# Two-layer modulated transformer with attention, retention and convolutional feed-forward

A Trainium2 kernel in Tile, and a series of changes to it. Each change is traced through the code, then its result is given.

The kernel runs 256 tokens, 128 context and 128 sample, through two layers of attention heads, retention heads and a gated convolutional feed-forward. `build_work` cuts the tiles of `w_in`, `w_out`, `w_up` and `w_down` into 768 pieces of eight; each piece is split on ScalarE and VectorE into `hi` and `lo` parts and multiplied on TensorE in three passes that accumulate in PSUM. Raw weights arrive by sync-queue DMA through `RAWB` slots that `pump` and `done` manage. Modulation vectors come partly from TensorE (`emit_mod`, `emit_modq`) and partly from VectorE dots (`emit_dot`) that `plan` spreads over the pieces. Attention, retention and table work runs as generators in `side`, one step or two per piece, and tile dependences over tagged slots order the engines.

## The inputs

The reference program's inputs, by name, type and shape:

~~~text
x_prompt: float32 [1, 128, 2048]
x_sample: float32 [1, 128, 2048]
cache_k: float32 [1, 2, 2, 128, 128]
cache_v: float32 [1, 2, 2, 128, 128]
state_ret: float32 [1, 2, 2, 8, 128, 128]
c: float32 [1, 2048]
c_ctx: float32 [2048]
w_mod: float32 [2, 2048, 12288]
b_mod: float32 [2, 12288]
w_in: float32 [2, 2048, 5632]
w_out: float32 [2, 2048, 2048]
ret_log_decay: float32 [2, 2, 8]
ret_gn: float32 [2, 1024]
att_sink: float32 [2, 8]
w_up: float32 [2, 2048, 11264]
conv_w: float32 [2, 3, 11264]
conv_b: float32 [2, 11264]
w_down: float32 [2, 5632, 2048]
final_gain: float32 [2048]
~~~

## The kernel

This version passes the check below.

~~~python
from collections import deque
from contextlib import ExitStack
import concourse.bass as bass
import concourse.tile as tile
from concourse import mybir
from concourse._compat import with_exitstack
F32 = mybir.dt.float32
F32R = mybir.dt.float32r
BF16 = mybir.dt.bfloat16
AF = mybir.ActivationFunctionType
ALU = mybir.AluOpType
AX = mybir.AxisListType
P = 128
D = 2048
KC = D // P
DEPTH = 2
NH = 8
FF = 5632
FC = FF // P
EPS = 1e-6
SCALE = 128 ** -0.5
PIECE = 8
UNIT = 16
LOOK = 3
RAWB = 5
THIRDS = ((0, 16), (16, 16), (32, 12))
_C = {}
_n = 0
for _name, _w in (("ident", 128), ("bmod", DEPTH * 96), ("perm", 128), ("cos", 128), ("sin", 128), ("diff", 128),
                  ("idx", 4), ("convw", DEPTH * 3 * 2 * FC),
                  ("convb", DEPTH * 2 * FC), ("gn", DEPTH * NH), ("gain", KC), ("sink", DEPTH * NH),
                  ("lgd", DEPTH * 2 * NH)):
    _C[_name] = (_n, _w)
    _n += _w
NCST = _n
WIDE = 8
WNAME = {"kv": "w_in", "q": "w_in", "ret": "w_in", "out": "w_out", "up": "w_up", "down": "w_down"}
def build_work():
    groups, items = [], []
    def add(kind, l, ns, kcs, **kw):
        groups.append(dict(kind=kind, l=l, ns=ns, kcs=kcs, key=f"{WNAME[kind]}{l}", parts=1, **kw))
        return len(groups) - 1
    def item(gi, kcs, part=0, major=0):
        order = [(i, kc) for kc in kcs[:major] for i in range(4)]
        order += [(i, kc) for i in range(4) for kc in kcs[major:]]
        items.append(dict(g=gi, order=order, part=part))
    def duo(ga, gb):
        order = [(i, kc) for kc in full[:12] for i in range(8)]
        order += [(i + k, kc) for i in range(0, 8, 2) for k in range(2) for kc in full[12:]]
        items.append(dict(g=ga, gb=gb, order=order, part=0))
    full = list(range(KC))
    mix = list(range(8, 16)) + list(range(8))
    for l in range(DEPTH):
        heads = [add("kv", l, [40, 41, 42, 43], full)]
        heads += [add("q", l, [32 + 4 * g + i for i in range(4)], full, g=g) for g in range(2)]
        heads += [add("ret", l, [h, 8 + h, 16 + h, 24 + h], full, h=h) for h in range(NH)]
        if l == 0:
            for q in range(3):
                for gi in heads[:WIDE]:
                    groups[gi]["parts"] = 4
                    item(gi, full[4 * q:4 * q + 4], q)
            for i in (0, 1, 2, 8, 3, 4, 9, 5, 6, 7, 10):
                item(heads[i], full[12:] if i < WIDE else full, 3 if i < WIDE else 0)
        else:
            duo(heads[0], heads[1])
            for gi in heads[2:]:
                item(gi, full)
        for j in range(4):
            item(add("out", l, [4 * j + i for i in range(4)], mix), mix, major=12 if j == 0 else 0)
        for t, (c0, nc_) in enumerate(THIRDS):
            for c in range(c0, c0 + nc_, 2):
                gi = add("up", l, [c, FC + c, c + 1, FC + c + 1], full, c=c, c0=c0)
                if c == 2:
                    duo(gi - 1, gi)
                elif c > 2:
                    item(gi, full)
            kcs = list(range(nc_))
            for j in range(4):
                gi = add("down", l, [4 * j + i for i in range(4)], kcs, c0=c0, last=t == len(THIRDS) - 1)
                item(gi, kcs, major=nc_ - 4 if j == 0 else 0)
    pieces, units, length = [], [], {}
    for it in items:
        g = groups[it["g"]]
        key = g["key"]
        for a in range(0, len(it["order"]), PIECE):
            if not units or units[-1]["key"] != key or units[-1]["n"] == UNIT:
                if units:
                    pieces[-1]["lastp"] = True
                units.append(dict(key=key, n=0, off=length.get(key, 0), tiles=[]))
            u = units[-1]
            tiles = it["order"][a:a + PIECE]
            pieces.append(dict(u=len(units) - 1, a=u["n"], it=it, first=a == 0, tiles=tiles, lastp=False))
            base = g.get("c0", 0) if g["kind"] == "down" else 0
            ns = g["ns"] + (groups[it["gb"]]["ns"] if "gb" in it else [])
            u["tiles"] += [(base + kc, ns[n]) for n, kc in tiles]
            u["n"] += PIECE
            length[key] = length.get(key, 0) + PIECE
    pieces[-1]["lastp"] = True
    return groups, items, pieces, units, length
MU = KC * KC // UNIT
PESEQ = [(0, 2), (0, 3)]
QSTART = [(0, 1 - i // 2, b) for b in range(4) for i in (0, 2)]
QMID = [(0, 4, 0), (1, 2, 1), (1, 2, 2), (1, 2, 3)]
QNORM = {("up", 0): (0, 5, 0), ("kv", 1): (1, 2, 0), ("up", 1): (1, 5, 0)}
QSEQ = QSTART + QMID + list(QNORM.values())
DVESEQ = [(l, v, u) for l, v, n in ((0, 4, 4), (0, 5, 4), (1, 1, 0), (1, 0, 0), (1, 4, 0), (1, 3, 0), (1, 5, 4))
          for u in range(n, KC)]
DSHARE = {"kv": 0.38, "q": 0.38, "ret": 0.38, "out": 0.42, "up": 0.36, "down": 0.42}
@with_exitstack
def body(ctx: ExitStack, tc: tile.TileContext, io):
    nc = tc.nc
    groups, items, pieces, units, _ = build_work()
    events = []
    mods = [("mod", (l, v, u)) for l, v in PESEQ for u in range(MU)]
    mods += [("modq", (*q, h)) for q in QMID for h in range(MU // 4)]
    dots = [(*d, k) for d in DVESEQ for k in range(2)]
    issued = [0, 0]
    gstart = {}
    for j, p in enumerate(pieces):
        g = groups[p["it"]["g"]]
        gstart.setdefault((g["kind"], g["l"]), j)
    def mod_event():
        if issued[0] < len(mods):
            events.append(mods[issued[0]])
            issued[0] += 1
    def dot_event():
        if issued[1] < len(dots):
            l, v, u, k = dots[issued[1]]
            events.append(("dot", (l, v, u, k)))
            if (u, k) == (KC - 1, 1):
                events.append(("dend", (l, v)))
            issued[1] += 1
    ahead = 3 * 2 * WIDE
    knots = [(ahead, 0), (gstart["out", 0] - 2, MU), (gstart["up", 0] - 4, 9 * MU // 4), (gstart["kv", 1] + 16, 9 * MU // 4),
             (gstart["out", 1] - 2, 3 * MU)]
    def quota(j, knots):
        if j <= knots[0][0]:
            return 0
        for (a, x), (b, y) in zip(knots, knots[1:]):
            if j <= b:
                return x + (y - x) * (j - a) // (b - a)
        return knots[-1][1]
    first_use = {0: "kv", 1: "kv", 2: "out", 3: "up", 4: "up", 5: "down"}
    due = [gstart[first_use[v], l] - 5 for l, v, u, k in dots]
    room = [0.0] * len(pieces)
    for j, p in enumerate(pieces):
        g = groups[p["it"]["g"]]
        ends = any(gstart[k] - 4 < j <= gstart[k] + 12 for k in QNORM)
        if j >= ahead and not ends:
            room[j] = DSHARE[g["kind"]]
    plan, credit, nd = [0] * len(pieces), 0.0, 0
    for j in range(len(pieces)):
        while nd < len(dots) and due[nd] <= j:
            plan[j], nd = plan[j] + 1, nd + 1
        rate = max([sum(x <= d for x in due[nd:]) / max(sum(room[j:d]), 0.1) for d in sorted(set(due[nd:]))], default=0)
        credit = min(credit + room[j] * rate, 2.0)
        if room[j] and credit >= 1 and nd < len(dots):
            plan[j], credit, nd = 1, credit - 1, nd + 1
    def startup(b, i):
        for h in range(MU // 8):
            events.append(("modq", (0, 1 - i // 2, b, MU // 8 * (i % 2) + h)))
    for i in range(4):
        startup(0, i)
        if i == 1:
            events.append(("norm1", None))
        if i == 2:
            events.append(("norm2", None))
    events.append(("hu", (0, 0, range(0, 4))))
    events.append(("fin", None))
    events.append(("presplit", 1))
    events.append(("h", (0, 0, range(0, 4))))
    events.append(("presplit", LOOK))
    events.append(("tables", 0))
    nq = 2 * WIDE
    for j, p in enumerate(pieces):
        g = groups[p["it"]["g"]]
        kind, l = g["kind"], g["l"]
        if "gb" in p["it"] and p["first"]:
            w = 0 if kind == "kv" else 1
            start = j
            q = QNORM[kind, l]
            for h in range(2):
                events.append(("modq", (*q, h)))
            events.append(("norm1", None))
            for h in range(2, 4):
                events.append(("modq", (*q, h)))
            events.append(("norm2", None))
            for k in range(2):
                events.append(("h", (l, w, range(k, k + 1))))
            chunks = deque(range(2, KC))
        hs = []
        if "gb" in p["it"]:
            if (j - start) % 3 != 2:
                for _ in range(2):
                    if chunks:
                        hs.append(chunks.popleft())
            if hs:
                hs = (l, w, hs)
        events.append(("piece", (j, hs)))
        if j < 3 * nq:
            q, i = divmod(j, nq)
            if i in (0, 4, 7, 10):
                startup(q + 1, (0, 4, 7, 10).index(i))
            if i >= 7 and i < 11:
                events.append(("hu", (0, 0, [4 * q + i - 3])))
            if i == 11:
                events.append(("fin", None))
            if i >= 11 and i < 15:
                events.append(("h", (0, 0, range(4 * q + i - 7, 4 * q + i - 6))))
        elif issued[0] + 1 < quota(j, knots):
            mod_event()
            mod_event()
        for _ in range(plan[j]):
            dot_event()
    events.append(("norm1", None))
    events.append(("norm2", None))
    loads, where = [], {}
    def need(key):
        if key not in where:
            where[key] = len(loads)
            loads.append(key)
    sp = 0
    for ev, arg in events:
        if ev in ("mod", "modq"):
            need((ev, arg))
        elif ev == "dot":
            need(("dot", arg[:3]))
        elif ev in ("presplit", "piece"):
            upto = min(arg[0] + LOOK + 1 if ev == "piece" else arg, len(pieces))
            while sp < upto:
                need(("main", pieces[sp]["u"]))
                sp += 1
    one = ctx.enter_context(tc.tile_pool(name="one", bufs=1))
    wp = ctx.enter_context(tc.tile_pool(name="wp", bufs=RAWB))
    sp_ = ctx.enter_context(tc.tile_pool(name="split", bufs=LOOK + 1))
    gp = ctx.enter_context(tc.tile_pool(name="grp", bufs=11))
    tp = ctx.enter_context(tc.tile_pool(name="tmp", bufs=1))
    ps_m = ctx.enter_context(tc.tile_pool(name="ps_m", bufs=5, space=bass.MemoryType.PSUM))
    ps_x = ctx.enter_context(tc.tile_pool(name="ps_x", bufs=2, space=bass.MemoryType.PSUM))
    ps_d = ctx.enter_context(tc.tile_pool(name="ps_d", bufs=1, space=bass.MemoryType.PSUM))
    cst = one.tile([P, NCST], F32, name="cst")
    xT = one.tile([P, KC, 256], F32, name="xT")
    hT = one.tile([P, KC, 512], F32R, name="hT")
    sc = one.tile([P, 2 * KC + 30], F32, name="sc")
    ones = one.tile([P, P], F32, name="ones")
    mean = one.tile([P, 1], F32, name="mean")
    mhalf = one.tile([P, 2], F32, name="mhalf")
    acc = one.tile([P, 2, D], F32, name="cbc")
    hua = one.tile([P, 4, 256], F32, name="hua")
    ssq = one.tile([P, 256], F32, name="ssq")
    rb = one.tile([P, 256], F32, name="rb")
    KT = one.tile([P, 2, 3, P], F32, name="KT")
    vtok = one.tile([P, 3, 2, P], F32, name="vtok")
    Dt = one.tile([P, NH, P], F32, name="Dt")
    dec = one.tile([P, 4, NH], F32, name="dec")
    def C(name, lo=0, n=None):
        o, w = _C[name]
        n = w - lo if n is None else n
        return cst[:, o + lo:o + lo + n]
    ident = C("ident")
    def aux():
        return ps_x.tile([P, 512], F32, tag="x", name="aux")
    modT = {}
    raw, consumed, nload = {}, [0] * len(loads), [0]
    def pump():
        while nload[0] < len(loads):
            i = nload[0]
            if len(raw) >= RAWB:
                return
            key = loads[i]
            t = wp.tile([P, UNIT * P], F32, tag="raw", name="raw")
            if key[0] == "main":
                u = units[key[1]]
                n = u["n"] * P
                src = io[u["key"]][u["off"] * P * P:(u["off"] + u["n"]) * P * P]
                nc.sync.dma_start(t[:, :n], src.rearrange("(p f) -> p f", p=P))
            else:
                src = io["w_" + key[0]]
                if key[0] == "dot":
                    at = (DVESEQ.index(key[1]),)
                else:
                    at = ((PESEQ if key[0] == "mod" else QSEQ).index(key[1][:-1]), key[1][-1])
                for i in at:
                    src = src[i]
                nc.sync.dma_start(t, src)
            raw[key] = t
            nload[0] += 1
    def done(key):
        consumed[where[key]] = 1
        del raw[key]
        pump()
    md = [None]
    for l in range(DEPTH):
        modT[l] = one.tile([P, 6, KC, 2], F32, tag="modT", name="modT", bufs=2)
    def new_mod():
        md[0] = ps_d.tile([P, 512], F32, name="md")
    def close_mod(ps, l, v, b=None):
        mod_fin()
        ev = tp.tile([P, 512], F32, tag="t2", name="mev", bufs=4)
        nc.scalar.copy(ev, ps)
        def fin(ps):
            if b is None:
                dst = modT[l][:, v, :, :]
                bias = C("bmod", l * 96 + v * KC, KC).rearrange("p (j c) -> p c j", j=4)
                nc.vector.tensor_tensor(dst.rearrange("p (j c) s -> p c j s", j=4),
                                        ps.rearrange("p (c j s) -> p c j s", c=4, j=4)[:, :, :, 0:2],
                                        bias.unsqueeze(3).to_broadcast([P, 4, 4, 2]), op=ALU.add)
            else:
                dst = modT[l][:, v, 4 * b:4 * b + 4, :]
                nc.vector.tensor_reduce(dst, ps.rearrange("p (c j s) -> p c s j", c=4, j=4)[:, :, 0:2, :], axis=AX.X,
                                        op=ALU.add)
                bias = C("bmod", l * 96 + v * KC + 4 * b, 4)
                nc.vector.tensor_tensor(dst, dst, bias.unsqueeze(2).to_broadcast([P, 4, 2]), op=ALU.add)
            if v in (1, 4):
                nc.vector.tensor_scalar_add(dst, dst, 1.0)
        pend.append((fin, ev))
    def emit_modq(l, v, b, h):
        key = ("modq", (l, v, b, h))
        t = raw[key]
        if h == 0:
            new_mod()
        nk = 4 * KC // MU
        for i in range(nk):
            kc = nk * h + i
            j = kc % 4
            nc.tensor.matmul(md[0][32 * j:32 * j + 32, :], sc[:, 2 * kc:2 * kc + 32], t[:, 512 * i:512 * i + 512],
                             start=kc < 4, stop=kc >= 12)
        done(key)
        if h == MU // 4 - 1:
            close_mod(md[0], l, v, b)
    def emit_mod(l, v, u):
        key = ("mod", (l, v, u))
        t = raw[key]
        if u == 0:
            new_mod()
        for j in range(4):
            nc.tensor.matmul(md[0][32 * j:32 * j + 32, :], sc[:, 2 * u:2 * u + 32], t[:, 512 * j:512 * j + 512],
                             start=u == 0, stop=u == MU - 1)
        done(key)
        if u == MU - 1:
            close_mod(md[0], l, v)
    def emit_dot(l, v, u, k):
        key = ("dot", (l, v, u))
        nc.vector.scalar_tensor_tensor(hua.rearrange("p c t -> p (c t)").bitcast(BF16), raw[key], 1.0, acc[:, k, :],
                                       op0=ALU.mult, op1=ALU.mult, accum_out=modT[l][:, v, u, k:k + 1])
        if k == 1:
            done(key)
    def end_dots(l, v):
        u = min(d[2] for d in DVESEQ if d[:2] == (l, v))
        dst = modT[l][:, v, u:, :]
        bias = C("bmod", l * 96 + v * KC + u, KC - u)
        nc.vector.tensor_tensor(dst, dst, bias.unsqueeze(2).to_broadcast([P, KC - u, 2]), op=ALU.add)
        if v in (1, 4):
            nc.vector.tensor_scalar_add(dst, dst, 1.0)
    def cond_task():
        nc.scalar.dma_start(acc, io["cb"])
        for _ in range(4):
            yield
        for k in range(2):
            for i in range(2):
                c = acc[:, k, 1024 * i:1024 * i + 1024]
                nc.scalar.activation(c, c, AF.Silu)
            yield
    pend = []
    def mod_fin():
        if not pend:
            return
        fin, ev = pend.pop()
        ps = aux()
        for i in range(4):
            nc.tensor.transpose(ps[:, P * i:P * i + P], ev[:, P * i:P * i + P], ident)
        fin(ps)
    side = deque()
    def step_side():
        mod_fin()
        while side:
            try:
                next(side[0])
                return
            except StopIteration:
                side.popleft()
    hi_t, lo_t = {}, {}
    nsplit = [0]
    def split_upto(n):
        while nsplit[0] < min(n, len(pieces)):
            j = nsplit[0]
            p = pieces[j]
            key = ("main", p["u"])
            r = raw[key][:, p["a"] * P:(p["a"] + PIECE) * P]
            hi = sp_.tile([P, PIECE * P], F32R, tag="hi", name="hi")
            lo = sp_.tile([P, PIECE * P], F32R, tag="lo", name="lo")
            nc.scalar.copy(hi, r)
            nc.vector.tensor_tensor(lo, r, hi.bitcast(F32), op=ALU.subtract)
            hi_t[j], lo_t[j] = hi, lo
            if p["lastp"]:
                done(key)
            nsplit[0] += 1
    def square(kc):
        x = xT[:, kc, :]
        if kc == 0:
            nc.scalar.activation(ssq, x, AF.Square)
        else:
            t = tp.tile([P, 256], F32, tag="t1", name="sq", bufs=4)
            nc.scalar.activation(t, x, AF.Square)
            if kc == KC - 1:
                diag[0] = t
            else:
                nc.vector.tensor_tensor(ssq, ssq, t, op=ALU.add)
    def chunks(t):
        return t.rearrange("p s (k t) -> p (s k) t", t=256)
    def square_out(kc):
        square(kc)
        nc.scalar.activation(chunks(acc)[:, kc, :], xT[:, kc, :], AF.Copy, scale=C("gain", kc, 1))
    def once(f, *args):
        f(*args)
        yield
    diag = [None]
    def norm1():
        ps = aux()
        for s in range(2):
            for t in (ssq, diag[0]):
                nc.tensor.matmul(ps[:, s:s + 1], t[:, P * s:P * s + P], mean, start=t is ssq, stop=t is not ssq)
        ms = tp.tile([P, 2], F32, tag="ms", name="ms")
        nc.vector.tensor_scalar_add(ms, ps[:, 0:2], EPS)
        rs = tp.tile([P, 2], F32, tag="rs", name="rs")
        nc.gpsimd.tensor_tensor(rs, ms, mhalf, op=ALU.pow)
        dg = tp.tile([P, 256], F32, tag="t1", name="dg", bufs=4)
        nc.vector.tensor_scalar_mul(dg[:, 0:P], ident, rs[:, 0:1])
        nc.scalar.activation(dg[:, P:256], ident, AF.Copy, scale=rs[:, 1:2])
        diag[0] = dg
    def norm2():
        ps = aux()
        nc.tensor.matmul(ps[:, 0:256], ones, diag[0], start=True, stop=True)
        nc.scalar.copy(rb, ps[:, 0:256])
        return ps
    hu = {}
    def emit_hu(l, w, kcs, ahead=True):
        m = modT[l]
        for kc in kcs:
            if ahead:
                u = hua[:, kc % 4, :]
            else:
                u = tp.tile([P, 256], F32, tag="t1", name="hu", bufs=4)
            hu[kc] = u
            for s in range(2):
                a = slice(P * s, P * s + P)
                nc.vector.scalar_tensor_tensor(u[:, a], xT[:, kc, a], m[:, 3 * w + 1, kc, s:s + 1], rb[:, a],
                                               op0=ALU.mult, op1=ALU.mult)
    def emit_h2(l, w, kc, between):
        m = modT[l]
        t = tp.tile([P, 2, 256], F32, tag="t2", name="ht", bufs=4)
        nc.vector.tensor_tensor(t, xT[:, kc:kc + 2, :], rb.unsqueeze(1).to_broadcast([P, 2, 256]), op=ALU.mult)
        between()
        for i in range(2):
            for s in range(2):
                a = slice(P * s, P * s + P)
                nc.scalar.activation(t[:, i, a], t[:, i, a], AF.Identity, bias=m[:, 3 * w, kc + i, s:s + 1],
                                     scale=m[:, 3 * w + 1, kc + i, s:s + 1])
        hi = hT[:, kc:kc + 2, 0:256]
        nc.scalar.copy(hi, t)
        nc.vector.tensor_tensor(hT[:, kc:kc + 2, 256:512], t, hi.bitcast(F32), op=ALU.subtract)
    def emit_h(l, w, kcs, between=None):
        m = modT[l]
        emit_hu(l, w, [kc for kc in kcs if kc not in hu], ahead=False)
        us = [hu.pop(kc) for kc in kcs]
        if between:
            between()
        for kc, u in zip(kcs, us):
            for s in range(2):
                a = slice(P * s, P * s + P)
                sh = m[:, 3 * w, kc, s:s + 1]
                nc.scalar.activation(hT[:, kc, a], u[:, a], AF.Identity, bias=sh)
        for kc, u in zip(kcs, us):
            for s in range(2):
                a = slice(P * s, P * s + P)
                sh = m[:, 3 * w, kc, s:s + 1]
                nc.vector.scalar_tensor_tensor(hT[:, kc, 256 + P * s:384 + P * s], u[:, a], sh,
                                               hT[:, kc, a].bitcast(F32), op0=ALU.add, op1=ALU.subtract)
    cur = {}
    def emit_piece(j):
        p = pieces[j]
        it = p["it"]
        gi = it["g"]
        g = groups[gi]
        if g["parts"] > 1:
            wide_piece(j, p, gi, g)
            return
        if "gb" in it:
            duo_piece(j, p, it)
            return
        if p["first"]:
            cur.clear()
            cur["ps"] = [None] * 4
            cur["n"] = [0] * 4
        nk = len(it["order"]) // 4
        fin = []
        for i, (n, kc) in enumerate(p["tiles"]):
            c = cur["n"]
            single = g["ns"][n] >= KC - 2 and last_add(g)
            b = n if single else n // 2 * 2
            if cur["ps"][b] is None:
                cur["ps"][b] = ps_m.tile([P, 512], F32, tag="m", name="acc")
            out = cur["ps"][b][:, 256 * (n - b):256 * (n - b) + 256]
            c[n] += 1
            src = Y(kc) if g["kind"] in ("out", "down") else hT[:, kc, :]
            triple(out, j, i, src, c[n] == 1 and n == b, c[n] == nk)
            if c[n] == nk and (single or n % 2 == 1):
                fin.append((n, cur["ps"][b], single))
            if i == PIECE // 2 - 1 and len(side) > 1:
                step_side()
        del hi_t[j], lo_t[j]
        for n, ps, single in fin:
            if single:
                evac_one(g, g["ns"][n], ps)
            else:
                evac(gi, g, n, ps)
        run_later()
    def wide_piece(j, p, gi, g):
        n0, part = p["tiles"][0][0], p["it"]["part"]
        ps = ps_m.tile([P, 512], F32, tag="m", name="acc")
        for i, (n, kc) in enumerate(p["tiles"]):
            out = ps[:, 256 * (n - n0):256 * (n - n0) + 256]
            k = kc % 4
            triple(out, j, i, hT[:, kc, :], k == 0, k == 3)
            if i == PIECE // 2 - 1 and len(side) > 1:
                step_side()
        del hi_t[j], lo_t[j]
        if part == 0:
            if n0 == 0:
                grp[gi] = gp.tile([P, 4, 256], F32, tag="g4", name="grp")
            nc.scalar.copy(grp[gi][:, n0:n0 + 2, :], ps.rearrange("p (n t) -> p n t", n=2))
        else:
            r = grp[gi][:, n0:n0 + 2, :]
            nc.vector.tensor_tensor(r, ps.rearrange("p (n t) -> p n t", n=2), r, op=ALU.add)
        if part == g["parts"] - 1 and n0 == 2:
            start_task(gi, g)
    def triple(out, j, i, src, first, last):
        hi, lo = (t[j][:, P * i:P * i + P] for t in (hi_t, lo_t))
        nc.tensor.matmul(out, hi, src[:, 0:256], start=first, stop=False, skip_group_check=True)
        nc.tensor.matmul(out, hi, src[:, 256:512], start=False, stop=False, skip_group_check=True)
        nc.tensor.matmul(out, lo, src[:, 0:256], start=False, stop=last, skip_group_check=True)
    def duo_piece(j, p, it):
        if p["first"]:
            cur.clear()
            cur["ps"] = [ps_m.tile([P, 512], F32, tag="m", name="acc") for _ in range(4)]
        for i, (n, kc) in enumerate(p["tiles"]):
            out = cur["ps"][n // 2][:, 256 * (n % 2):256 * (n % 2) + 256]
            triple(out, j, i, hT[:, kc, :], kc == 0 and n % 2 == 0, kc == KC - 1)
        del hi_t[j], lo_t[j]
        n, kc = p["tiles"][-1]
        if kc == KC - 1:
            gi = it["gb"] if n >= 4 else it["g"]
            evac(gi, groups[gi], n % 4, cur["ps"][n // 2])
        run_later()
    def start_task(gi, g):
        kind, l, r = g["kind"], g["l"], grp.pop(gi)
        if kind == "kv":
            side.append(kv_task(l, r))
        elif kind == "q":
            side.append(q_task(l, g["g"], r))
        elif kind == "ret":
            side.append(ret_task(l, g["h"], r))
    ytile = {}
    def Y(kc, new=False):
        if new and kc // 2 not in ytile:
            ytile[kc // 2] = gp.tile([P, 2, 512], F32R, tag="g4", name="ypair")
        return ytile[kc // 2][:, kc % 2, :]
    grp = {}
    later, fresh = [], []
    def run_later():
        for t in list(later):
            if next(t, None) is None:
                later.remove(t)
        later.extend(fresh)
        fresh.clear()
    def last_add(g):
        return g["kind"] == "out" or g["kind"] == "down" and g["last"]
    def evac_one(g, nt, ps):
        l, v = g["l"], 2 if g["kind"] == "out" else 5
        for s in range(2):
            a = slice(P * s, P * s + P)
            nc.vector.scalar_tensor_tensor(xT[:, nt, a], ps[:, a], modT[l][:, v, nt, s:s + 1], xT[:, nt, a],
                                           op0=ALU.mult, op1=ALU.add)
        fresh.append(once(square_out if g["kind"] == "down" and l == DEPTH - 1 else square, nt))
        if nt == KC - 1:
            ytile.clear()
    def evac(gi, g, n, ps):
        kind, l = g["kind"], g["l"]
        pv = ps.rearrange("p (n t) -> p n t", n=2)
        if kind == "up":
            c = g["c"] + n // 2
            fresh.append(ffn_pair(l, pv, c, c - g["c0"]))
        elif kind in ("kv", "q", "ret"):
            if n == 1:
                grp[gi] = gp.tile([P, 4, 256], F32, tag="g4", name="grp")
            nc.scalar.copy(grp[gi][:, n - 1:n + 1, :], pv)
            if n == 3:
                start_task(gi, g)
        else:
            nt = g["ns"][n - 1]
            v = 2 if kind == "out" else 5
            t = tp.tile([P, 512], F32, tag="t2", name="gx", bufs=4)
            tv = t.rearrange("p (n t) -> p n t", n=2)
            for i in range(2):
                for s in range(2):
                    nc.scalar.activation(tv[:, i, P * s:P * s + P], pv[:, i, P * s:P * s + P], AF.Copy,
                                         scale=modT[l][:, v, nt + i, s:s + 1])
            nc.vector.tensor_tensor(xT[:, nt:nt + 2, :], tv, xT[:, nt:nt + 2, :], op=ALU.add)
            for i in range(2):
                if last_add(g):
                    fresh.append(once(square_out if kind == "down" and l == DEPTH - 1 else square, nt + i))
            if nt + 1 == KC - 1:
                ytile.clear()
            if nt == 0 and kind == "down" and g["last"] and l + 1 < DEPTH:
                side.append(layer_tables(l + 1))
    def ffn_pair(l, pv, c, ca):
        o = []
        cv = tp.tile([P, 2, 2, P], F32, tag="t2", name="cv", bufs=4)
        for k in range(2):
            f = c + k * FC
            src = pv[:, k, :].rearrange("p (s t) -> p s t", s=2)
            t = cv[:, k, :, :]
            w = C("convw", (l * 3 + 1) * 2 * FC + f, 1)
            nc.scalar.activation(t, src, AF.Identity, bias=C("convb", l * 2 * FC + f, 1), scale=w)
        yield True
        for k in range(2):
            f = c + k * FC
            src = pv[:, k, :].rearrange("p (s t) -> p s t", s=2)
            t = cv[:, k, :, :]
            w = [C("convw", (l * 3 + j) * 2 * FC + f, 1) for j in range(3)]
            nc.vector.scalar_tensor_tensor(t[:, :, 1:P], src[:, :, 0:P - 1], w[0], t[:, :, 1:P],
                                           op0=ALU.mult, op1=ALU.add)
            nc.vector.scalar_tensor_tensor(t[:, :, 0:P - 1], src[:, :, 1:P], w[2], t[:, :, 0:P - 1],
                                           op0=ALU.mult, op1=ALU.add)
            o.append(t.rearrange("p s t -> p (s t)"))
        yield True
        nc.scalar.activation(o[0], o[0], AF.Silu)
        nc.vector.tensor_tensor(o[1], o[0], o[1], op=ALU.mult)
        yield True
        split_act(ca, o[1])
    def split_act(kc, src):
        y = Y(kc, True)
        nc.scalar.copy(y[:, 0:256], src)
        nc.vector.tensor_tensor(y[:, 256:512], src, y[:, 0:256].bitcast(F32), op=ALU.subtract)
    def layer_tables(l):
        for d in range(2):
            lg = C("lgd", (2 * l + d) * NH, NH)
            nc.vector.tensor_scalar_mul(dec[:, d, :], lg, C("idx", d, 1))
            nc.vector.tensor_scalar_mul(dec[:, 2 + d, :], lg, C("idx", 2 + d, 1))
        nc.scalar.activation(dec, dec, AF.Exp)
        nc.vector.tensor_scalar_mul(dec[:, 2:4, :], dec[:, 2:4, :], SCALE)
        yield
        for h in range(NH):
            t = tp.tile([P, 256], F32, tag="t1", name="dtmp", bufs=4)[:, 0:P]
            nc.vector.tensor_scalar(Dt[:, h, :], C("diff"), 0.0, C("lgd", 2 * l * NH + h, 1), op0=ALU.max,
                                    op1=ALU.mult)
            nc.vector.tensor_scalar(t, C("diff"), 0.0, C("lgd", (2 * l + 1) * NH + h, 1), op0=ALU.min,
                                    op1=ALU.mult)
            nc.vector.tensor_tensor(Dt[:, h, :], Dt[:, h, :], t, op=ALU.subtract)
            yield
        nc.scalar.activation(Dt, Dt, AF.Exp)
        nc.vector.tensor_tensor(Dt, Dt, ident.unsqueeze(1).to_broadcast([P, NH, P]), op=ALU.add)
        yield
    def rope(dst, src, n):
        ps = aux()
        v = ps[:, 0:n * P].rearrange("p (n t) -> p n t", n=n)
        nc.tensor.matmul(v, C("perm"), src, start=True, stop=True)
        t = tp.tile([P, 4, P], F32, tag="t2", name="rt", bufs=4)[:, 0:n, :]
        nc.vector.tensor_tensor(t, v, C("sin").unsqueeze(1).to_broadcast([P, n, P]), op=ALU.mult)
        nc.vector.tensor_tensor(dst, src, C("cos").unsqueeze(1).to_broadcast([P, n, P]), op=ALU.mult)
        nc.vector.tensor_tensor(dst, dst, t, op=ALU.add)
    def kv_task(l, r):
        nc.scalar.dma_start(KT[:, :, 2, :], io["cache_kT"][l])
        nc.scalar.dma_start(vtok[:, 2, :, :], io["cache_v"][l])
        yield
        nc.scalar.dma_start(io["new_kT"][l], r[:, 0:2, 0:P])
        nc.scalar.dma_start(io["new_vT"][l], r[:, 2:4, 0:P])
        rope(KT[:, :, 1, :], r[:, 0:2, P:256], 2)
        nc.scalar.copy(KT[:, :, 0, :], r[:, 0:2, 0:P])
        ps = aux()
        for s in range(2):
            for k in range(2):
                nc.tensor.transpose(ps[:, (2 * s + k) * P:(2 * s + k + 1) * P], r[:, 2 + k, P * s:P * s + P], ident)
        nc.scalar.copy(vtok[:, 0:2, :, :], ps.rearrange("p (s k d) -> p s k d", s=2, k=2))
        yield
    def q_task(l, g, r):
        yield
        rope(r[:, :, P:256], r[:, :, P:256], 4)
        yield
        batches = ((0, range(4)), (1, range(2)), (1, range(2, 4)))
        prs = {}
        def scores(j):
            s, heads = batches[j]
            nh = len(heads)
            nb = 4 // nh
            ps = aux()
            for i, h in enumerate(heads):
                rhs = KT[:, g, 0, :] if s == 0 else KT[:, g, 1:3, :]
                nc.tensor.matmul(ps[:, i * nb * P:(i + 1) * nb * P], r[:, h, P * s:P * s + P], rhs,
                                 start=True, stop=True)
            sv = ps.rearrange("p (h k) -> p h k", h=nh)
            st = tp.tile([P, 5, 4], F32, tag="st", name="st", bufs=2)
            mx, es, sm, rc, nm = (st[:, i, 0:nh] for i in range(5))
            sink = C("sink", l * NH + 4 * g + heads[0], nh)
            nc.vector.tensor_reduce(mx, sv, axis=AX.X, op=ALU.max)
            nc.vector.scalar_tensor_tensor(mx, mx, SCALE, sink, op0=ALU.mult, op1=ALU.max)
            nc.vector.tensor_tensor(es, sink, mx, op=ALU.subtract)
            nc.vector.tensor_scalar_mul(nm, mx, -1.0)
            pr = tp.tile([P, 512], F32, tag="t2", name="pr", bufs=4)
            pv = pr.rearrange("p (h k) -> p h k", h=nh)
            nc.scalar.activation(es, es, AF.Exp)
            for i in range(nh):
                nc.scalar.activation(pv[:, i, :], sv[:, i, :], AF.Exp, bias=nm[:, i:i + 1], scale=SCALE,
                                     accum_out=sm[:, i:i + 1])
            prs[j] = pr, pv, sm, es, rc, nh, nb
        def norm(j):
            pr, pv, sm, es, rc, nh, nb = prs[j]
            nc.vector.tensor_tensor(sm, sm, es, op=ALU.add)
            nc.vector.reciprocal(rc, sm)
            nc.vector.tensor_tensor(pv, pv, rc.unsqueeze(2).to_broadcast([P, nh, nb * P]), op=ALU.mult)
            prs[j] = pr
        def flip(j):
            pr = prs.pop(j)
            ps = aux()
            for i in range(4):
                nc.tensor.transpose(ps[:, P * i:P * i + P], pr[:, P * i:P * i + P], ident)
            pt = tp.tile([P, 512], F32, tag="t2", name="pt", bufs=4)
            nc.scalar.copy(pt, ps)
            prs[j, "t"] = pt
        def mix(j):
            s, heads = batches[j]
            nh = len(heads)
            nb = 4 // nh
            ps = aux()
            o = ps[:, 0:nh * P].rearrange("p (h t) -> p h t", h=nh)
            ptv = prs.pop((j, "t")).rearrange("p (h b t) -> p h b t", h=nh, b=nb)
            for b in range(nb):
                nc.tensor.matmul(o, vtok[:, s + b, g, :], ptv[:, :, b, :], start=b == 0, stop=b == nb - 1)
            for i in range(0, nh, 2):
                c = 8 + 4 * g + heads[i]
                Y(c, True)
                yt = ytile[c // 2]
                hi = yt[:, :, P * s:P * s + P]
                nc.scalar.copy(hi, o[:, i:i + 2, :])
                nc.vector.tensor_tensor(yt[:, :, 256 + P * s:384 + P * s], o[:, i:i + 2, :], hi.bitcast(F32),
                                        op=ALU.subtract)
        for step in ([(scores, 0)], [(norm, 0), (scores, 1)], [(flip, 0), (norm, 1)], [(mix, 0), (scores, 2)],
                     [(flip, 1), (norm, 2)], [(mix, 1)], [(flip, 2)], [(mix, 2)]):
            for f, j in step:
                f(j)
            yield
    s0 = {}
    horder = []
    for it in items:
        g = groups[it["g"]]
        if g["kind"] == "ret" and it["part"] == g["parts"] - 1:
            horder.append((g["l"], g["h"]))
    def load_s0(i):
        if i >= len(horder):
            return
        l, h = horder[i]
        s0[l, h] = gp.tile([P, 2, P], F32, tag="s0", name="s0", bufs=2)
        nc.scalar.dma_start(s0[l, h], io["state"][l, h])
    def ret_task(l, h, r):
        yield
        q, k, v = (r[:, i, :] for i in range(3))
        ps = aux()
        for s in range(2):
            a = slice(P * s, P * s + P)
            nc.tensor.matmul(ps[:, a], k[:, a], q[:, a], start=True, stop=True)
            nc.tensor.transpose(ps[:, 256 + P * s:384 + P * s], v[:, a], ident)
        ra = tp.tile([P, 4, P], F32, tag="t2", name="ra", bufs=4)
        st, vt = ra[:, 0:2, :], ra[:, 2:4, :]
        nc.vector.scalar_tensor_tensor(st, ps[:, 0:256].rearrange("p (s t) -> p s t", s=2), SCALE,
                                       Dt[:, h, :].unsqueeze(1).to_broadcast([P, 2, P]), op0=ALU.mult, op1=ALU.mult)
        nc.scalar.copy(vt, ps[:, 256:512].rearrange("p (s t) -> p s t", s=2))
        ps2 = aux()
        nc.tensor.transpose(ps2[:, 0:P], k[:, 0:P], ident)
        rk = tp.tile([P, 4, P], F32, tag="t2", name="rk", bufs=4)
        kt, vd = rk[:, 0, :], rk[:, 1:3, :]
        nc.scalar.copy(kt, ps2[:, 0:P])
        nc.scalar.activation(r[:, 3, :], r[:, 3, :], AF.Silu)
        yield
        for d in range(2):
            nc.vector.tensor_scalar_mul(vd[:, d, :], vt[:, 0, :], dec[:, 2 + d, h:h + 1])
        ps = aux()
        for s in range(2):
            nc.tensor.matmul(ps[:, P * s:P * s + P], st[:, s, :], vt[:, s, :], start=True, stop=True)
        nc.tensor.matmul(ps[:, 256:512], q[:, P:256], s0[l, h], start=True, stop=True)
        ro = tp.tile([P, 4, P], F32, tag="t2", name="ro", bufs=4)
        o, kv = ro[:, 0:2, :], ro[:, 2:4, :]
        nc.scalar.copy(o, ps[:, 0:256].rearrange("p (s t) -> p s t", s=2))
        yield
        for d in range(2):
            nc.vector.scalar_tensor_tensor(o[:, 1, :], ps[:, 256 + P * d:384 + P * d], dec[:, d, h:h + 1], o[:, 1, :],
                                           op0=ALU.mult, op1=ALU.add)
        ps = aux()
        nc.tensor.matmul(ps[:, 0:256], kt, vd, start=True, stop=True)
        nc.scalar.copy(kv, ps[:, 0:256].rearrange("p (s t) -> p s t", s=2))
        nc.scalar.dma_start(io["new_state"][l, h], kv)
        bs = tp.tile([P, 2, 6], F32, tag="bs", name="bs")
        ag = tp.tile([P, 2, 2], F32, tag="ag", name="ag")
        rs = tp.tile([P, 2], F32, tag="grs", name="grs")
        for s in range(2):
            nc.vector.bn_stats(bs[:, s, :], o[:, s, :])
        for s in range(2):
            nc.vector.bn_aggr(ag[:, s, :], bs[:, s, :])
        nc.vector.tensor_scalar_add(rs, ag[:, :, 1], EPS)
        nc.gpsimd.tensor_tensor(rs, rs, mhalf, op=ALU.pow)
        yield
        for s in range(2):
            nc.vector.tensor_scalar(o[:, s, :], o[:, s, :], ag[:, s, 0:1], rs[:, s:s + 1], op0=ALU.subtract,
                                    op1=ALU.mult)
        yield
        ps = aux()
        for s in range(2):
            nc.tensor.transpose(ps[:, P * s:P * s + P], o[:, s, :], ident)
        yf = tp.tile([P, 256], F32, tag="t1", name="ry", bufs=4)
        nc.vector.scalar_tensor_tensor(yf, ps[:, 0:256], C("gn", l * NH + h, 1), r[:, 3, :], op0=ALU.mult,
                                       op1=ALU.mult)
        split_act(h, yf)
        load_s0(horder.index((l, h)) + 2)
        yield
    with tc.manual_schedule():
        nc.gpsimd.memset(sc, 0.0)
        nc.sync.dma_start(sc[:, 0:2 * KC], io["cc"])
        pump()
        early = _C["perm"][0]
        nc.scalar.dma_start(cst[:, :early], io["cst"][:, :early])
        for i in range(2):
            nc.scalar.dma_start(xT[:, 8 * i:8 * i + 8, :], io["xT"][:, 8 * i:8 * i + 8, :])
        nc.gpsimd.memset(ones, 1.0)
        nc.gpsimd.memset(mean, 1.0 / D)
        nc.gpsimd.memset(mhalf, -0.5)
        nc.scalar.activation(sc[:, 0:2 * KC], sc[:, 0:2 * KC], AF.Silu)
        for kc in range(KC):
            square(kc)
        for ev, arg in events:
            if ev == "mod":
                emit_mod(*arg)
            elif ev == "dot":
                emit_dot(*arg)
            elif ev == "dend":
                end_dots(*arg)
            elif ev == "modq":
                emit_modq(*arg)
            elif ev == "presplit":
                split_upto(arg)
            elif ev == "fin":
                mod_fin()
            elif ev == "norm1":
                while later or fresh:
                    run_later()
                norm1()
                mod_fin()
            elif ev == "norm2":
                norm2()
            elif ev == "tables":
                nc.scalar.dma_start(cst[:, early:], io["cst"][:, early:])
                load_s0(0)
                load_s0(1)
                side.append(layer_tables(arg))
                side.append(cond_task())
            elif ev == "hu":
                emit_hu(*arg)
            elif ev == "h":
                emit_h(*arg)
            else:
                j, hs = arg
                if hs:
                    emit_h2(hs[0], hs[1], hs[2][0], lambda: split_upto(j + LOOK + 1))
                else:
                    split_upto(j + LOOK + 1)
                emit_piece(j)
                step_side()
        for i, (a, b) in enumerate(((0, 1), (1, 4), (4, 8), (8, 12), (12, 16))):
            nc.vector.tensor_tensor(xT[:, a:b, :], chunks(acc)[:, a:b, :],
                                    rb.unsqueeze(1).to_broadcast([P, b - a, 256]), op=ALU.mult)
            (nc.sync, nc.scalar)[i % 2].dma_start(io["yT"][:, a:b, :], xT[:, a:b, :])
def layout(inputs):
    import numpy as np
    a = {k: np.asarray(v) for k, v in inputs.items()}
    f = np.float32
    arrays = {}
    groups, _, _, units, length = build_work()
    for key, n in length.items():
        arrays[key] = np.empty(n * P * P, f)
    tiled = {}
    for u in units:
        key = u["key"]
        if key not in tiled:
            w = a[key[:-1]][int(key[-1])]
            tiled[key] = w.reshape(w.shape[0] // P, P, w.shape[1] // P, P)
        t = tiled[key][[k for k, _ in u["tiles"]], :, [n for _, n in u["tiles"]], :]
        arrays[key][u["off"] * P * P:(u["off"] + u["n"]) * P * P] = t.transpose(1, 0, 2).reshape(-1)
    wm = a["w_mod"].reshape(DEPTH, MU // 4, 4 * KC // MU, P, 6, 4, 512)
    arrays["w_modq"] = np.stack([wm[l, :, :, :, v, b].transpose(0, 2, 1, 3).reshape(MU // 4, P, UNIT * P) for l, v, b in QSEQ])
    wm = a["w_mod"].reshape(DEPTH, MU, KC // MU, P, 6, D)
    arrays["w_mod"] = np.stack([wm[l, :, :, :, v].transpose(0, 2, 1, 3).reshape(MU, P, UNIT * P) for l, v in PESEQ])
    wm = a["w_mod"].reshape(DEPTH, D, 6, KC, P)
    arrays["w_dot"] = np.stack([wm[l, :, v, u].T for l, v, u in DVESEQ])
    arrays["cb"] = np.ascontiguousarray(np.broadcast_to(np.stack([a["c_ctx"].reshape(D), a["c"].reshape(D)]), (P, 2, D)))
    xp = a["x_prompt"].reshape(P, KC, P).transpose(2, 1, 0)
    xs = a["x_sample"].reshape(P, KC, P).transpose(2, 1, 0)
    arrays["xT"] = np.ascontiguousarray(np.concatenate([xp, xs], axis=2))
    arrays["cache_kT"] = np.ascontiguousarray(a["cache_k"][0].transpose(0, 3, 1, 2))
    arrays["cache_v"] = np.ascontiguousarray(a["cache_v"][0].transpose(0, 2, 1, 3))
    arrays["state"] = np.ascontiguousarray(a["state_ret"][0].transpose(0, 2, 3, 1, 4))
    cst = np.zeros((P, NCST), f)
    def put(name, v):
        o, w = _C[name]
        cst[:, o:o + w] = np.asarray(v, f).reshape(P, w)
    i = np.arange(P)
    put("ident", np.eye(P))
    j = i % 64
    perm = np.zeros((P, P))
    low = j < 32
    perm[i[low] + 32, i[low]] = -1.0
    perm[i[~low] - 32, i[~low]] = 1.0
    put("perm", perm)
    inv = f(10000.0) ** (-np.arange(32, dtype=f) / f(32))
    ang_r = (i // 64).astype(f)[:, None] * inv
    ang_c = (i % 64).astype(f)[:, None] * inv
    ang = np.concatenate([ang_r, ang_r, ang_c, ang_c], axis=1)
    put("cos", np.cos(ang).T)
    put("sin", np.sin(ang).T)
    put("diff", i[None, :] - i[:, None])
    put("idx", np.stack([i + 1, P - i, P - 1 - i, i], axis=1))
    put("bmod", a["b_mod"].reshape(DEPTH * 96, P).T)
    put("convw", a["conv_w"].reshape(-1, P).T)
    put("convb", a["conv_b"].reshape(-1, P).T)
    put("gn", a["ret_gn"].reshape(-1, P).T)
    put("gain", a["final_gain"].reshape(-1, P).T)
    put("sink", np.broadcast_to(a["att_sink"].reshape(-1), (P, DEPTH * NH)))
    put("lgd", np.broadcast_to(a["ret_log_decay"].reshape(-1), (P, DEPTH * 2 * NH)))
    arrays["cst"] = cst
    cc = np.stack([a["c_ctx"].reshape(KC, P).T, a["c"].reshape(KC, P).T], axis=2)
    arrays["cc"] = np.ascontiguousarray(cc.reshape(P, 2 * KC))
    return arrays
OUTS = {
    "yT": (P, KC, 256),
    "new_kT": (DEPTH, P, 2, P),
    "new_vT": (DEPTH, P, 2, P),
    "new_state": (DEPTH, NH, P, 2, P),
}
def kernel(**inputs):
    import numpy as np
    import concourse.bacc as bacc
    from concourse.bass_utils import run_bass_kernel_spmd
    nc = bacc.Bacc("TRN2", target_bir_lowering=False, num_devices=1, dynamic_dma_scratch_size=1024)
    arrays = {f"in_{k}": v for k, v in layout(inputs).items()}
    io = {}
    for k, v in arrays.items():
        io[k[3:]] = nc.dram_tensor(k, v.shape, mybir.dt.from_np(v.dtype), kind="ExternalInput").ap()
    for k, s in OUTS.items():
        io[k] = nc.dram_tensor(f"out_{k}", s, F32, kind="ExternalOutput").ap()
    with tile.TileContext(nc) as tc:
        body(tc, io)
    r = run_bass_kernel_spmd(nc, [arrays], core_ids=[0])
    res = {k: np.asarray(r.results[0][f"out_{k}"]) for k in OUTS}
    y = res["yT"].transpose(2, 1, 0).reshape(256, D)
    nk = res["new_kT"].transpose(0, 2, 3, 1)[None]
    nv = res["new_vT"].transpose(0, 2, 3, 1)[None]
    ns = res["new_state"].transpose(0, 3, 1, 2, 4)[None]
    out = (y[None, :P], y[None, P:], nk, nv, ns)
    return tuple(np.ascontiguousarray(o) for o in out)
~~~

## The check

Each version is built for the chip and then run in the instruction-level simulator with its race detector on. The run must end, and the outputs must be finite and agree with the reference within bounds. A version can fail by a data race (a PSUM bank conflict among them), a semaphore race, a deadlock, NaN or inf, wrong values, a read of memory that it has not written, or a refusal by the build. The simulator fills memory that was never written with NaN and refuses most reads of bytes that still belong to an earlier tile. Tile gives a tile its slot at its first write; tiles of one tag take their slots in the order in which the code first writes them, while other ready work may be reordered; a deadlock over slots is found when the kernel is built.

## Change 1, to the kernel above

~~~diff
--- before.py
+++ after.py
@@ -150,12 +150,12 @@
             room[j] = DSHARE[g["kind"]]
     plan, credit, nd = [0] * len(pieces), 0.0, 0
     for j in range(len(pieces)):
+        credit = min(credit + room[j], 2.0) if nd < len(dots) else 0.0
+        if room[j] and credit >= 1:
+            plan[j], credit, nd = 1, credit - 1, nd + 1
         while nd < len(dots) and due[nd] <= j:
-            plan[j], nd = plan[j] + 1, nd + 1
-        rate = max([sum(x <= d for x in due[nd:]) / max(sum(room[j:d]), 0.1) for d in sorted(set(due[nd:]))], default=0)
-        credit = min(credit + room[j] * rate, 2.0)
-        if room[j] and credit >= 1 and nd < len(dots):
-            plan[j], credit, nd = 1, credit - 1, nd + 1
+            plan[j] += 1
+            nd += 1
     def startup(b, i):
         for h in range(MU // 8):
             events.append(("modq", (0, 1 - i // 2, b, MU // 8 * (i % 2) + h)))
@@ -400,7 +400,7 @@
         if kc == 0:
             nc.scalar.activation(ssq, x, AF.Square)
         else:
-            t = tp.tile([P, 256], F32, tag="t1", name="sq", bufs=4)
+            t = tp.tile([P, 256], F32, tag="t1", name="sq", bufs=3)
             nc.scalar.activation(t, x, AF.Square)
             if kc == KC - 1:
                 diag[0] = t
@@ -424,7 +424,7 @@
         nc.vector.tensor_scalar_add(ms, ps[:, 0:2], EPS)
         rs = tp.tile([P, 2], F32, tag="rs", name="rs")
         nc.gpsimd.tensor_tensor(rs, ms, mhalf, op=ALU.pow)
-        dg = tp.tile([P, 256], F32, tag="t1", name="dg", bufs=4)
+        dg = tp.tile([P, 256], F32, tag="t1", name="dg", bufs=3)
         nc.vector.tensor_scalar_mul(dg[:, 0:P], ident, rs[:, 0:1])
         nc.scalar.activation(dg[:, P:256], ident, AF.Copy, scale=rs[:, 1:2])
         diag[0] = dg
@@ -440,7 +440,7 @@
             if ahead:
                 u = hua[:, kc % 4, :]
             else:
-                u = tp.tile([P, 256], F32, tag="t1", name="hu", bufs=4)
+                u = tp.tile([P, 256], F32, tag="t1", name="hu", bufs=3)
             hu[kc] = u
             for s in range(2):
                 a = slice(P * s, P * s + P)
@@ -651,7 +651,7 @@
         nc.vector.tensor_scalar_mul(dec[:, 2:4, :], dec[:, 2:4, :], SCALE)
         yield
         for h in range(NH):
-            t = tp.tile([P, 256], F32, tag="t1", name="dtmp", bufs=4)[:, 0:P]
+            t = tp.tile([P, 256], F32, tag="t1", name="dtmp", bufs=3)[:, 0:P]
             nc.vector.tensor_scalar(Dt[:, h, :], C("diff"), 0.0, C("lgd", 2 * l * NH + h, 1), op0=ALU.max,
                                     op1=ALU.mult)
             nc.vector.tensor_scalar(t, C("diff"), 0.0, C("lgd", (2 * l + 1) * NH + h, 1), op0=ALU.min,
@@ -815,7 +815,7 @@
         ps = aux()
         for s in range(2):
             nc.tensor.transpose(ps[:, P * s:P * s + P], o[:, s, :], ident)
-        yf = tp.tile([P, 256], F32, tag="t1", name="ry", bufs=4)
+        yf = tp.tile([P, 256], F32, tag="t1", name="ry", bufs=3)
         nc.vector.scalar_tensor_tensor(yf, ps[:, 0:256], C("gn", l * NH + h, 1), r[:, 3, :], op0=ALU.mult,
                                        op1=ALU.mult)
         split_act(h, yf)
~~~

The change paces the modulation dots by accumulated `room[j]` credit alone, serves overdue dots after the credit step, and cuts every `t1` tile request from four buffers to three. Two things are to be checked: whether `plan` issues every entry of `dots` exactly once, after `acc` is ready and before `modT` is read, and whether three `t1` slots cover `diag[0]`, `dg` and their neighbours without a circular wait.

`ahead` is 48, so `room[j]` is zero below piece 48, and credit at 0.38 a piece first reaches 1 at `j` = 50. `cond_task` takes its last `Silu` step after piece 9, so every dot follows `acc`. The 200 `dots` fall due at `j` = 115, 179, 379, 499 and 563. Credit alone runs short three times, and the `while` loop adds 4 at 179, 10 at 499 and 7 at 563. `plan[j] += 1` stands after the assignment of 1, so no count is lost, and at `nd` = 200 credit becomes 0.0. Each due point lies five pieces before the first group that reads that part of `modT`, and `dend` follows the last dot.

All five `t1` requests say `bufs=3`. `hu`, `dtmp`, `ry` and every `sq` but the last are written and read within one call or step. Only `diag[0]` outlives its call: `norm1` emits the matmuls on the last `sq` above `dg`, and `norm2` reads `dg`. One tile is held, two slots turn over, and every wait points to earlier code.

Verdict: it passes the check.

Result: the version passed the check.

## Change 2, to the kernel above

~~~diff
--- before.py
+++ after.py
@@ -22,7 +22,7 @@
 PIECE = 8
 UNIT = 16
 LOOK = 3
-RAWB = 5
+RAWB = 6
 THIRDS = ((0, 16), (16, 16), (32, 12))
 _C = {}
 _n = 0
~~~

The change raises `RAWB` from five to six, so the `wp` pool holds one more raw weight tile and `pump` may run one load further ahead. Two things are to be checked: whether six `raw` tiles fit in each SBUF partition beside all the other pools, and whether `pump` issues each load into a slot whose previous readers come earlier in the code.

Sizes are per partition, rounded up to 32 bytes. Pool `one` holds `hT` 32,768, `xT` and `acc` 16,384 each, `cst` 6,496 for 1,620 columns, `hua` and `Dt` 4,096 each, `KT` and `vtok` 3,072 each, and 4,544 of small tiles: 90,912. A `raw` tile is 16 × 128 × 4 = 8,192, so six take 49,152. `split` takes 2 × 4 × 4,096 = 32,768, and `grp` takes 11 × 4,096 + 2 × 1,024 = 47,104. The four pools reach 219,936 bytes.

`tmp`, opened last in SBUF, needs 4 × 1,024 for `t1`, 4 × 2,048 for `t2` and 384 for `ms`, `rs`, `st`, `bs`, `ag` and `grs`: 12,672. The Trainium skill's page "SBUF — State Buffer" gives 224 KiB active per partition, 229,376 bytes. At most 9,440 remain for `tmp`; the total is 232,608.

`pump` stops at `len(raw) >= RAWB`, and `done` deletes a key after its last reader is emitted, so slot reuse follows earlier readers. That place holds, but `tmp` has no room.

Verdict: the build refuses it.

Result: the version was refused by the build.

~~~text
ValueError: Not enough space for pool "tmp" with 12.375 kb per partition, max_allocated=0 in MemoryType.SB. There was 8.0625 kb per partition left
  Pool allocated at kernel.py:237
  line 958, in kernel: body(tc, io)
~~~

## Change 3, on top of change 1

~~~diff
--- before.py
+++ after.py
@@ -22,7 +22,7 @@
 PIECE = 8
 UNIT = 16
 LOOK = 3
-RAWB = 5
+RAWB = 6
 THIRDS = ((0, 16), (16, 16), (32, 12))
 _C = {}
 _n = 0
~~~

The change raises `RAWB` from five to six in the version whose `t1` tiles have three buffers, adding one raw weight tile to the `wp` pool. Two things are to be checked: whether the sixth `raw` tile fits in each SBUF partition given what three `t1` slots leave free, and whether `pump` and `done` keep every key in `raw` until its last reader is emitted.

Three `t1` slots give `tmp` 3 × 1,024 + 4 × 2,048 + 384 = 11,648 bytes per partition, 1,024 below what four slots take. A `raw` tile is `UNIT * P` = 2,048 fp32 values, 8,192 bytes, so six fill 49,152. The pools opened before `tmp` also include `one` with 90,912 (`hT` alone 32,768, `xT` and `acc` 16,384 each), `split` with eight tiles of 4,096, 32,768, and `grp` with 11 × 4,096 + 2 × 1,024 = 47,104.

Those four sum to 219,936. The Trainium skill's page "SBUF — State Buffer" puts the active partition at 224 KiB, 229,376 bytes, which leaves at most 9,440 for a pool of 11,648. The total of 231,584 exceeds the partition by 2,208 bytes.

On the keys, `emit_mod` and `emit_modq` call `done(key)` below their matmuls, `emit_dot` calls it only at `k == 1`, and `split_upto` calls it at `lastp`, after `hi` and `lo` are made. Every key outlives its last reader. The bookkeeping holds, but `tmp` cannot be placed.

Verdict: the build refuses it.

Result: the version was refused by the build.

~~~text
ValueError: Not enough space for pool "tmp" with 11.375 kb per partition, max_allocated=0 in MemoryType.SB. There was 8.0625 kb per partition left
  Pool allocated at kernel.py:237
  line 958, in kernel: body(tc, io)
~~~

## Change 4, on top of change 1

~~~diff
--- before.py
+++ after.py
@@ -150,12 +150,12 @@
             room[j] = DSHARE[g["kind"]]
     plan, credit, nd = [0] * len(pieces), 0.0, 0
     for j in range(len(pieces)):
-        credit = min(credit + room[j], 2.0) if nd < len(dots) else 0.0
-        if room[j] and credit >= 1:
+        while nd < len(dots) and due[nd] <= j:
+            plan[j], nd = plan[j] + 1, nd + 1
+        rate = max([sum(x <= d for x in due[nd:]) / max(sum(room[j:d]), 0.1) for d in sorted(set(due[nd:]))], default=0)
+        credit = min(credit + room[j] * rate, 2.0)
+        if room[j] and credit >= 1 and nd < len(dots):
             plan[j], credit, nd = 1, credit - 1, nd + 1
-        while nd < len(dots) and due[nd] <= j:
-            plan[j] += 1
-            nd += 1
     def startup(b, i):
         for h in range(MU // 8):
             events.append(("modq", (0, 1 - i // 2, b, MU // 8 * (i % 2) + h)))
~~~

The change restores the rate-based pacing of the dots, with overdue dots served before the credit step, and keeps three buffers for every `t1` tile. Two things are to be checked: whether the assignment of 1 to `plan[j]` never discards dots the `while` loop has just counted, and whether three `t1` slots suffice for `sq`, `dg`, `hu`, `dtmp` and `ry` under this order.

`due` is 115, 179, 379, 499 and 563 for the first 24, 48, 112, 176 and 200 dots. `room` from piece 48 to 562 sums to 179.0, so `rate` starts at 200 / 179.0 = 1.117. Each step adds at least `room[j]` times dots left over room left, and under one dot stays as credit, so dots left stay below 1 + 1.117 × room left. Room left at the first four due points is 152.46, 135.06, 58.08 and 17.40, which means at least 29, 49, 135 and 180 dots planned. At `j` = 562 one dot at most is left, and the rate gives it a whole credit. The `while` loop counts nothing, so the assignment of 1 discards nothing.

All five `t1` requests say `bufs=3`. `sq` is added into `ssq` inside `square`, `hu` is consumed inside `emit_h`, `dtmp` by the next `subtract`, `ry` by `split_act`. Only `diag[0]` persists: the last `sq` until `norm1`, then `dg` until `norm2`. Two slots always turn over on earlier readers.

Verdict: it passes the check.

Result: the version passed the check.

## Change 5, to the kernel above

~~~diff
--- before.py
+++ after.py
@@ -789,11 +789,12 @@
         nc.tensor.matmul(ps[:, 256:512], q[:, P:256], s0[l, h], start=True, stop=True)
         ro = tp.tile([P, 4, P], F32, tag="t2", name="ro", bufs=4)
         o, kv = ro[:, 0:2, :], ro[:, 2:4, :]
+        load_s0(horder.index((l, h)) + 2)
         nc.scalar.copy(o, ps[:, 0:256].rearrange("p (s t) -> p s t", s=2))
-        yield
         for d in range(2):
             nc.vector.scalar_tensor_tensor(o[:, 1, :], ps[:, 256 + P * d:384 + P * d], dec[:, d, h:h + 1], o[:, 1, :],
                                            op0=ALU.mult, op1=ALU.add)
+        yield
         ps = aux()
         nc.tensor.matmul(ps[:, 0:256], kt, vd, start=True, stop=True)
         nc.scalar.copy(kv, ps[:, 0:256].rearrange("p (s t) -> p s t", s=2))
@@ -815,7 +816,7 @@
         ps = aux()
         for s in range(2):
             nc.tensor.transpose(ps[:, P * s:P * s + P], o[:, s, :], ident)
-        yf = tp.tile([P, 256], F32, tag="t1", name="ry", bufs=4)
+        yf = tp.tile([P, 256], F32, tag="t1", name="ry", bufs=3)
         nc.vector.scalar_tensor_tensor(yf, ps[:, 0:256], C("gn", l * NH + h, 1), r[:, 3, :], op0=ALU.mult,
                                        op1=ALU.mult)
         split_act(h, yf)
~~~

The change adds a `load_s0` call after the `s0` matmul in `ret_task`, keeps the one after `split_act`, moves a `yield` below the `o` updates, and requests three `t1` buffers for `yf`. Two things are to be checked: whether every `load_s0` DMA gets one of two `s0` slots without waiting on a later matmul, and whether tag `t1` may mix `bufs` values.

Both calls pass `horder.index((l, h)) + 2`, and the `tables` event has loaded entries 0 and 1 into the two `s0` slots. In the first `ret_task` the matmul on `s0[l, h]` is the only reader of entry 0. The added call stands below it, so the DMA for entry 2 takes a slot freed by an earlier instruction. The kept call asks for a second tile of that same entry, but it stands after `split_act`, below the `yf` request. The moved `yield` leaves `ps` read before the next `aux()`. No load emitted up to `yf` waits on a later matmul.

Tag `t1` has by then been requested 24 times with `bufs=4`: 15 `sq`, one `dg` and eight `dtmp` from `layer_tables`, which leaves `side` before any `ret_task` runs. The first `ret_task` then asks for `yf` with `tag="t1"` and `bufs=3`. Tiles of one tag share one set of slots, so the tag has one count, and three contradicts four.

The build stops at that `yf` request, before the kept `load_s0` is reached.

Verdict: the build refuses it.

Result: the version was refused by the build.

~~~text
AssertionError: In a pool, same tags must have the same bufs, align_bytes and offset, but bufs 3 != 4 or align_bytes 32 != 32 or offset None != None for t1
  line 875, in body: emit_piece(j)
  line 510, in emit_piece: step_side()
  line 378, in step_side: next(side[0])
  line 819, in ret_task: yf = tp.tile([P, 256], F32, tag="t1", name="ry", bufs=3)
~~~
